# A change to a kernel

A Trainium2 kernel in raw Bass for eight cores. Each change is traced through the code before it is run; then its result is given, and at the end why.

## The inputs

From the reference program:

~~~python
D_MODEL = 1024
BATCH = 16
SEQ = 256
DEPTH = 2
DEC_BATCH = 8
DEC_SEQ = 2048
PAST_LEN = 256
EPS = 1e-6
NEG_INF = -1e30
GRID_W = 64
N_A_LAYERS = (DEPTH + 1) // 2
N_C_LAYERS = DEPTH // 2
H_A = 4
DK_A = 128
DV_A = 128
A_KEY = H_A * DK_A
A_WIDTH = H_A * DV_A
HGRN_CHUNK = 32
H_B = 8
DH_B = 64
B_WIDTH = H_B * DH_B
NA_KH = 8
NA_KW = 16
NA_COL_BLOCK = 16
NA_BAND = NA_COL_BLOCK + NA_KW
NA_N_COL_BLOCKS = GRID_W // NA_COL_BLOCK
CTX_Q_BLOCK = 128
EVEN_SPLITS = (A_KEY, A_KEY, A_KEY, A_WIDTH, A_WIDTH, B_WIDTH, B_WIDTH, B_WIDTH, B_WIDTH)
EVEN_IN = 3 * A_KEY + 2 * A_WIDTH + 4 * B_WIDTH
W_C = 1024
H_C = 8
BW_C = W_C // H_C
CONV_W = 4
RG_C = 8.0
def setup_inputs(seed: int = 0) -> dict:
    key = jax.random.key(seed)
    ks = jax.random.split(key, 24)
    def nrm(k, shape, s):
        return jax.random.normal(k, shape, jnp.float32) * s
    x_prompt = nrm(ks[0], (BATCH, SEQ, D_MODEL), 1.0)
    x_sample = nrm(ks[1], (DEC_BATCH, DEC_SEQ, D_MODEL), 1.0)
    state_hgrn = nrm(ks[2], (DEC_BATCH, N_A_LAYERS, 2, H_A, DK_A, DV_A), 0.5)
    cache_na_k = nrm(ks[3], (DEC_BATCH, N_A_LAYERS, H_B, PAST_LEN, DH_B), 1.0)
    cache_na_v = nrm(ks[4], (DEC_BATCH, N_A_LAYERS, H_B, PAST_LEN, DH_B), 1.0)
    state_rglru = nrm(ks[5], (DEC_BATCH, N_C_LAYERS, 2, W_C), 0.5)
    c = nrm(ks[6], (DEC_BATCH, D_MODEL), 1.0)
    c_ctx = nrm(ks[7], (D_MODEL,), 1.0)
    norm_gain = 1.0 + nrm(ks[8], (DEPTH, D_MODEL), 0.02)
    w_mod = nrm(ks[9], (DEPTH, D_MODEL, 3 * D_MODEL), D_MODEL ** -0.5)
    b_mod = nrm(ks[10], (DEPTH, 3 * D_MODEL), 0.02)
    w_in_even = nrm(ks[11], (N_A_LAYERS, D_MODEL, EVEN_IN), D_MODEL ** -0.5)
    w_out_even = nrm(ks[12], (N_A_LAYERS, A_WIDTH + B_WIDTH, D_MODEL), (A_WIDTH + B_WIDTH) ** -0.5)
    hgrn_lb_logits = nrm(ks[13], (2, N_A_LAYERS + 1, A_KEY), 0.5)
    hgrn_out_gain = 1.0 + nrm(ks[14], (N_A_LAYERS, H_A, DV_A), 0.02)
    na_rel_bias = nrm(ks[15], (N_A_LAYERS, H_B, 2 * NA_KH - 1, 2 * NA_KW - 1), 0.1)
    w_in_odd = nrm(ks[16], (N_C_LAYERS, D_MODEL, 2 * W_C), D_MODEL ** -0.5)
    w_out_odd = nrm(ks[17], (N_C_LAYERS, W_C, D_MODEL), W_C ** -0.5)
    conv_w = nrm(ks[18], (N_C_LAYERS, CONV_W, W_C), CONV_W ** -0.5)
    conv_b = nrm(ks[19], (N_C_LAYERS, W_C), 0.02)
    rg_gate_w = nrm(ks[20], (N_C_LAYERS, 2, 2, H_C, BW_C, BW_C), BW_C ** -0.5)
    rg_gate_b = nrm(ks[21], (N_C_LAYERS, 2, 2, W_C), 0.02)
    a_pow = jax.random.uniform(ks[22], (N_C_LAYERS, 2, W_C), jnp.float32, 0.9, 0.999)
    a_base = a_pow ** (1.0 / RG_C)
    rg_lambda = jnp.log(a_base) - jnp.log1p(-a_base)
    final_gain = 1.0 + nrm(ks[23], (D_MODEL,), 0.02)
    return {'x_prompt': x_prompt, 'x_sample': x_sample, 'state_hgrn': state_hgrn,
            'cache_na_k': cache_na_k, 'cache_na_v': cache_na_v, 'state_rglru': state_rglru,
            'c': c, 'c_ctx': c_ctx, 'norm_gain': norm_gain, 'w_mod': w_mod, 'b_mod': b_mod,
            'w_in_even': w_in_even, 'w_out_even': w_out_even, 'hgrn_lb_logits': hgrn_lb_logits,
            'hgrn_out_gain': hgrn_out_gain, 'na_rel_bias': na_rel_bias,
            'w_in_odd': w_in_odd, 'w_out_odd': w_out_odd, 'conv_w': conv_w, 'conv_b': conv_b,
            'rg_gate_w': rg_gate_w, 'rg_gate_b': rg_gate_b, 'rg_lambda': rg_lambda,
            'final_gain': final_gain}
~~~

## The kernel

This version passes the check below. Parts that the changes do not touch are left out, as marked.

~~~python
import numpy as np
import concourse.bass as bass
import concourse.mybir as mybir
from concourse.bass_utils import run_bass_kernel_spmd
F32 = mybir.dt.float32
BF16 = mybir.dt.bfloat16
AF = mybir.ActivationFunctionType
ALU = mybir.AluOpType
EPS = 1e-6
class Sig:
    def __init__(self, nc, name, book, whole):
        self.sem = nc.alloc_semaphore(name=name)
# ... lines 13 to 15 left out
    def up(self, key, by=1):
        self.n += by
        self.book[key] = self.n
        return self.sem, by
    def at(self, key):
        return self.sem, self.book[key] if self.whole else 1
# ... lines 22 to 31 left out
    def wait_ge(self, sem, value):
        k = id(sem)
        if self.seen.get(k, 0) < value:
            self.e.wait_ge(sem, value)
            self.seen[k] = value
# ... lines 37 to 42 left out
    def f32(self, n):
        n = (n + 1) // 2 * 2
        assert self.off + n <= self.n, (self.name, self.off, n, self.n)
        v = self.t[:, self.off:self.off + n]
        self.off += n
        return v
    def bf16(self, n):
        m = (n + 3) // 4 * 2
        assert self.off + m <= self.n, (self.name, self.off, m, self.n)
        v = self.t[:, self.off:self.off + m].bitcast(BF16)
        self.off += m
        return v[:, 0:n]
    def reset(self):
        self.off = 0
V_COND, V_NG, V_BMOD, V_LBL, V_OG, V_CW, V_CB, V_GB, V_LAM, V_SRG, NV = 0, 16, 32, 80, 96, 100, 132, 140, 172, 188, 204
SEQS = [(0, 2048, 0, [(0, 2048, -1)]), (2048, 512, 1, [(0, 256, 0), (256, 256, 1)])]
BANDS = [0, 8, 24, 32]
def build_once(book, whole):
    nc = bass.Bass("TRN2", target_bir_lowering=False)
    sg = Signals(nc, book, whole)
    def din(name, shape):
        return nc.dram_tensor(name, list(shape), F32, kind="ExternalInput").ap()
    def dout(name, shape):
        return nc.dram_tensor(name, list(shape), F32, kind="ExternalOutput").ap()
# ... lines 67 to 76 left out
    w_out_e = din("w_out_e", [1024, 1024])
    w_in_o = din("w_in_o", [1024, 2048])
    w_out_o = din("w_out_o", [1024, 1024])
# ... lines 80 to 84 left out
    o_rg = dout("o_rg", [2, 2, 1024])
    xres = nc.dram_tensor("xres", [2560, 1024], F32, kind="Internal").ap()
    gscr = nc.dram_tensor("gscr", [2, 128, 2048], F32, kind="Internal").ap()
    psum = nc.alloc_psum_tensor("psum", [128, 4096], F32).ap()
    banks = [psum[:, 512 * i:512 * (i + 1)] for i in range(8)]
    PA = Arena(nc, "persist", 25700)
    LA = Arena(nc, "phase", 27400)
# ... lines 92 to 96 left out
    ident_f, ones_f, masks = cst[:, 0:128], cst[:, 128:256], cst[:, 256:512].rearrange("p (d t) -> p d t", d=2)
    ident_b = PA.bf16(128)
# ... lines 99 to 111 left out
    rgfin = PA.f32(32).rearrange("p (s d c) -> p s d c", s=2, d=2)
# ... lines 113 to 123 left out
    plan = [("pre",)]
# ... lines 125 to 146 left out
    def lay(ph):
        LA.reset()
        L = NS()
        kind = ph[0]
        if kind == "pre":
            L.raw = [LA.f32(2048).rearrange("p (k n) -> p k n", k=4) for _ in range(4)]
# ... lines 153 to 160 left out
            L.xn = [LA.bf16(1024) for _ in range(8)]
            L.stats = LA.f32(40)
        if kind == "hgrn":
# ... lines 164 to 178 left out
            L.gs = [LA.bf16(512) for _ in range(5)]
            L.sq = LA.f32(512)
            L.rs = [LA.f32(512) for _ in range(2)]
            L.t1 = LA.f32(512)
            L.AB = [[LA.f32(64).rearrange("p (a n) -> p a n", a=2) for _ in range(2)] for _ in range(2)]
# ... lines 184 to 195 stand in the diff
            L.KcT = [LA.bf16(256) for _ in range(2)]
            L.Vc = [LA.bf16(512).rearrange("p (c h m) -> p c h m", c=2, h=2) for _ in range(2)]
            L.rd = LA.f32(512)
# ... lines 199 to 216 stand in the diff
    lays = [lay(ph) for ph in plan]
    def hg_units(h):
        return [(1, h, 0), (0, h, 1), (0, h, 0)]
    def hg_nb(u):
# ... lines 221 to 233 left out
    def hg_place(si, d, n):
        N = 32 if si == 0 else 8
# ... lines 236 to 301 left out
    def at_step(hp, *k):
        return 13 * hp + AT_KINDS.index(k)
# ... lines 304 to 318 left out
    def at_extra():
# ... lines 320 to 324 left out
        for hp in range(4):
# ... lines 326 to 330 left out
            else:
                N = [("N", w, i) for w in range(2) for i in range(4)]
# ... lines 333 to 356 left out
    def at_o(hh, a, j):
        return grid(banks[4 + hh])[:, 4 * (a % 2):4 * (a % 2) + 4, 16 * j:16 * j + 16]
    def rg_turn(c, d, b, gt):
        return 25 * c + (10 * d + 2 * b + gt if gt is not None else 20 + b)
    def rg_s(L, c, d):
        return L.a[(2 * c + 2) % 3] if d == 0 else L.u[(c + 1) % 2][1]
# ... lines 363 to 369 left out
    def out_turned(k):
        return banks[4 + k // 2].bitcast(BF16)[:, 512 * (k % 2):512 * (k % 2 + 1)]
    RG_BLOCKS = [slice(512 * b, 512 * (b + 1)) for b in range(5)]
    def pe_program(pe):
        q = Once(pe)
        def mm8(out, w, c0, n, rhs_of, last):
            for k in range(8):
                ins = pe.matmul(out, lhsT=w[:, k, c0:c0 + n], rhs=rhs_of(k), start=k == 0, stop=k == 7)
            ins.then_inc(*last)
        def turn_tile(p, i, L):
            q.wait_ge(*sg["xn"].at((p, i)))
            if i >= 4 and i % 4 == 0:
# ... lines 382 to 388 stand in the diff
                w = L.wm[cb % 2]
                q.wait_ge(*sg["silub"].at(0))
                q.wait_ge(*sg["wm_dve"].at((l, cb)))
                q.wait_ge(*sg["wm_act"].at((l, cb)))
                if cb < 4:
                    for jj in range(4):
# ... lines 395 to 397 left out
                        for k in range(8):
                            ins = pe.matmul(banks[2 + j % 2][:, 0:2], lhsT=w[:, k, jj * 128:(jj + 1) * 128], rhs=L.silub[:, k, :], start=k == 0, stop=k == 7)
                        ins.then_inc(*sg["mod_mm"].up((l, j)))
                else:
                    q.wait_ge(*sg["screp"].at(0))
                    for c in range(2):
                        if (l, cb) > (0, 4):
                            q.wait_ge(*sg["gate_bc"].at((l, 4, c) if cb == 5 else (0, 5, c)))
                        for k in range(8):
                            ins = pe.matmul(banks[c], lhsT=L.screp[:, k, c, :], rhs=w[:, k, :], start=k == 0, stop=k == 7)
# ... lines 408 to 507 left out
        def attn(p, L):
# ... lines 509 to 539 left out
            def S(n):
                hp, kind, i = AT_STEPS[n]
                QT, KT = L.QT[hp % 2], L.KT[hp % 2]
# ... lines 543 to 545 left out
                q.wait_ge(*sg["at_taken_dve"].at(("Q", hp, {"P": 4, "C": i, "R": i // 2}[kind])))
                if kind == "C":
                    q.wait_ge(*sg["at_taken_dve"].at(("KC", hp)))
                    for c in range(2):
                        for hh in range(2):
                            hs = slice(64 * hh, 64 * hh + 64)
                            ins = pe.matmul(banks[2 * hh + c], lhsT=L.KcT[hp % 2][hs, 128 * c:128 * (c + 1)], rhs=QT[hs, 512 * i:512 * (i + 1)], start=True, stop=True, tile_position=(64 * hh, 0))
                            if c == 1:
                                ins.then_inc(*sg["at_s"].up((n, hh)))
                elif kind == "P":
                    q.wait_ge(*sg["at_taken_dve"].at(("K", hp, 4)))
                    for seg in range(2):
                        for c in range(2):
                            for hh in range(2):
                                hs, t0, k0 = slice(64 * hh, 64 * hh + 64), 2048 + 256 * seg, 4096 + 256 * seg + 128 * c
                                ins = pe.matmul(banks[2 * hh + seg][:, 256 * c:256 * (c + 1)], lhsT=KT[hs, k0:k0 + 128], rhs=QT[hs, t0:t0 + 256], start=True, stop=True, tile_position=(64 * hh, 0))
                                if seg == 1 and c == 1:
                                    ins.then_inc(*sg["at_s"].up((n, hh)))
                else:
                    for ci, ch in enumerate(at_chunks(i)):
                        q.wait_ge(*sg["at_taken_dve"].at(("K", hp, ch // 2)))
                        for j in range(4):
                            for hh in range(2):
# ... lines 569 to 572 left out
                                if ch == at_chunks(i)[-1] and j == 3:
                                    ins.then_inc(*sg["at_s"].up((n, hh)))
            def PV(n):
# ... lines 576 to 584 left out
                for hh in range(2):
# ... lines 586 to 589 left out
                    if kind == "C":
                        for c in range(2):
                            ins = pe.matmul(banks[4 + hh], lhsT=L.Vc[hp % 2][:, c, hh, :], rhs=P[:, 512 * c:512 * (c + 1)], start=c == 0, stop=False)
                    elif kind == "P":
                        for seg in range(2):
                            for c in range(2):
                                ins = pe.matmul(banks[4 + hh][:, 256 * seg:256 * (seg + 1)], lhsT=L.Vp[:, 2 * seg + c, hh, :], rhs=P[:, 512 * seg + 256 * c:512 * seg + 256 * (c + 1)], start=c == 0, stop=c == 1)
# ... lines 597 to 604 left out
            for n in range(52):
                S(n)
                for x in AT_X[n][0]:
                    X(x)
                if n >= 1:
                    PV(n - 1)
                for x in AT_X[n][1]:
# ... lines 612 to 617 stand in the diff
                    if i >= 2:
                        q.wait_ge(*sg["out_res"].at((p, i - 2, half)))
                    for k in range(8):
                        q.wait_ge(*sg["woutg"].at((p, c, k)))
                        ins = pe.matmul(banks[2 * (i % 2) + half], lhsT=yT_all[:, k, 128 * i:128 * (i + 1)], rhs=L.woutg[c][:, k, 512 * half:512 * (half + 1)], start=k == 0, stop=k == 7)
# ... lines 623 to 628 left out
        def rg(p, L):
            turns = []
            def turn(done):
# ... lines 632 to 635 left out
                return banks[5 + n % 3]
            def xb(c, b):
# ... lines 638 to 641 left out
                mm8(banks[b], wslot["rg", c], 256 * (c // 2 % 2), 128, lambda k: hT_all[:, k, RG_BLOCKS[b]], sg["rg_xmm"].up((c, b)))
            def gates(c, d, b):
                q.wait_ge(*sg["rg_xcb"].at((c, b // 4)))
# ... lines 645 to 663 left out
        for p, ph in enumerate(plan):
# ... lines 665 to 667 left out
    def act_program(act):
        q = Once(act)
        def rms(p, i, xt, junk, ssq):
            act.activation(out=junk, in_=xt, func=AF.Square, accum_out=ssq).then_inc(*sg["ssq"].up((p, i)))
            q.wait_ge(*sg["ssq"].at((p, i)))
            act.activation(out=ssq, in_=ssq, func=AF.Sqrt, scale=1.0 / 1024, bias=EPS).then_inc(*sg["rms"].up((p, i)))
        def turned(p, l, g):
            q.wait_ge(*sg["xnT"].at((p, 4 * g + 3)))
# ... lines 676 to 699 left out
        def hgrn(p, L):
# ... lines 701 to 717 left out
            def Lf(u):
                n = 8 * hg_nb(u)
                before = hg_before(u, 1)
                for d in (1, 0):
# ... lines 722 to 727 left out
                    act.activation(out=dst, in_=halves(L.th[d][:, 0:64 * n], n), func=AF.Ln, scale=nhoml[:, d, u[1]:u[1] + 1],
                                   bias=fbias[:, d, u[1]:u[1] + 1]).then_inc(*sg["hg_ln"].up((u, d)))
# ... lines 730 to 752 left out
            def KV(si, h, d, g):
                if d == 1 and g == (3 if si == 0 else 0) and h >= 1:
                    q.wait_ge(*sg["hg_o"].at((si, h - 1, 3 if si == 0 else 0, 1)))
                for n in hg_blocks(d, g):
                    j = hg_place(si, d, n)
                    if not hg_starts(si, j):
                        if j == 0:
                            q.wait_ge(*sg["hg_Sx"].at((h, d)))
                            src = L.Sx[d]
                        else:
                            q.wait_ge(*sg["hg_N"].at((si, h, d, j - 1)))
                            src = L.N[d][(j - 1) % 2]
# ... lines 765 to 782 left out
            def S(si, h, g):
# ... lines 784 to 792 left out
                act.activation(out=L.rs[m % 2], in_=hg_bank("S", si, h, g), func=AF.Ln, scale=1.0 / 128, bias=EPS).then_inc(*sg["hg_taken_act"].up(("S", si, h, g)))
# ... lines 794 to 799 left out
        def attn(p, L):
            def X(x):
                if x[0] == "G":
                    hp, b = x[1:]
                    if hp >= 2:
                        q.wait_ge(*sg["at_y"].at(5 * (hp - 2) + 4))
                    q.wait_ge(*sg["at_x"].at(x))
                    act.activation(out=L.gs[hp % 2][:, 512 * b:512 * (b + 1)], in_=at_xbank(x), func=AF.Silu).then_inc(*sg["at_taken_act"].up(x))
# ... lines 808 to 820 left out
                elif x[0] == "N":
# ... lines 822 to 825 left out
                    act.activation(out=L.stage[n % 2], in_=at_xbank(x), func=AF.Copy).then_inc(*sg["at_taken_act"].up(x))
            def E(n, hh):
# ... lines 828 to 830 left out
                if kind == "R":
                    w = 256 * len(at_chunks(i))
                    q.wait_ge(*sg["at_add"].at((n, hh)))
                    act.activation(out=L.P[hh][n % 2][:, 0:w], in_=L.sb[hh][:, 0:w], func=AF.Exp).then_inc(*sg["at_p"].up((n, hh)))
                else:
                    q.wait_ge(*sg["at_s"].at((n, hh)))
                    act.activation(out=L.P[hh][n % 2], in_=psum[:, 1024 * hh:1024 * (hh + 1)], func=AF.Exp).then_inc(*sg["at_p"].up((n, hh)))
            def D(n):
# ... lines 839 to 842 left out
                for hh in range(2):
                    q.wait_ge(*sg["at_pv"].at((n, hh)))
                    act.activation(out=rd[64 * hh:64 * hh + 64, :], in_=banks[4 + hh][64 - 64 * hh:128 - 64 * hh, :], func=AF.Ln).then_inc(*sg["at_ln"].up((m, hh)))
# ... lines 846 to 849 left out
            for n in range(52):
# ... lines 851 to 853 left out
                E(n, 1)
                if n >= 1 and at_last(n - 1):
                    D(n - 1)
                for x in AT_X[n][1]:
# ... lines 858 to 863 stand in the diff
                if l == 0 and i >= 5 and i % 4 == 1:
                    turned(p, 1, i // 4 - 1)
            if l == 0:
                turned(p, 1, 4)
        def rg(p, L):
            def tap(c):
                xc = L.xc[c % 2]
                for s_, cols in ((0, slice(0, 2048)), (1, slice(2048, 2560))):
                    for b in (range(4) if s_ == 0 else (4,)):
                        q.wait_ge(*sg["rg_xmm"].at((c, b)))
                    if c >= 2:
                        q.wait_ge(*sg["rg_v"].at((c - 2, 1)))
                        q.wait_ge(*sg["rg_xcb"].at((c - 2, s_)))
                    act.activation(out=xc[:, cols], in_=psum[:, cols], func=AF.Identity, scale=cw[:, 2, c:c + 1],
                                   bias=vt[:, V_CB + c:V_CB + c + 1]).then_inc(*sg["rg_tap"].up((c, s_)))
            def tanh(c, d):
                a, u = L.a[(2 * c + d) % 3], L.u[c % 2][d]
                if 2 * c + d >= 3:
                    before = 2 * c + d - 3
                    q.wait_ge(*sg["rg_scan"].at((before // 2, before % 2)))
                if c >= 1:
                    q.wait_ge(*sg["rg_mul"].at((c - 1, d)))
                if c >= 2 and d == 0:
                    q.wait_ge(*sg["rg_y"].at(c - 2))
                for b in range(5):
                    for gt, dst in ((0, a), (1, u)):
                        q.wait_ge(*sg["rg_gtmm"].at((c, d, b, gt)))
                        act.activation(out=dst[:, RG_BLOCKS[b]], in_=banks[5 + rg_turn(c, d, b, gt) % 3], func=AF.Tanh, scale=0.5,
                                       bias=gbh[:, d, gt, c:c + 1]).then_inc(*sg["rg_taken"].up((c, d, b, gt)))
            def silu(c, b):
                if b == 0 and c >= 1:
                    q.wait_ge(*sg["rg_y"].at(c - 1))
                q.wait_ge(*sg["rg_gmm"].at((c, b)))
                act.activation(out=L.gs[:, RG_BLOCKS[b]], in_=banks[5 + rg_turn(c, 0, b, None) % 3], func=AF.Silu).then_inc(*sg["rg_taken"].up((c, 0, b, None)))
            def decay(c):
                for d in range(2):
                    a = L.a[(2 * c + d) % 3]
                    q.wait_ge(*sg["rg_taken"].at((c, d, 4, 1)))
                    act.activation(out=a, in_=a, func=AF.Exp, scale=cc4[:, d, c:c + 1], bias=cc4[:, d, c:c + 1]).then_inc(*sg["rg_a"].up((c, d)))
                for d in range(2):
                    q.wait_ge(*sg["rg_a"].at((c, d)))
                    if c >= 1:
                        q.wait_ge(*(sg["rg_scan"].at((c - 1, 1)) if d == 0 else sg["rg_sum"].at(c - 1)))
                    act.activation(out=rg_s(L, c, d), in_=L.a[(2 * c + d) % 3], func=AF.Square).then_inc(*sg["rg_a2"].up((c, d)))
                for d in range(2):
                    s_ = rg_s(L, c, d)
                    q.wait_ge(*sg["rg_a2"].at((c, d)))
                    act.activation(out=s_, in_=s_, func=AF.Sqrt, scale=-0.25, bias=0.25).then_inc(*sg["rg_s"].up((c, d)))
# ... lines 912 to 930 left out
        act.activation(out=cc1, in_=cc1, func=AF.Ln, bias=1.0).then_inc(*sg["cc_sp"].up(0))
        for p, ph in enumerate(plan):
            stages[ph[0]](p, *ph[1:], lays[p])
            act.drain().then_inc(*sg["phase_end"].up(("act", p)))
            act.wait_ge(sg["phase_end"].sem, 5 * (p + 1))
    def dve_program(dve):
        q = Once(dve)
        def tt(out, in0, in1, op):
            return dve.tensor_tensor(out=out, in0=in0, in1=in1, op=op)
        def ts(out, in0, s1, op0, s2=None, op1=None):
            if op1 is None:
                return dve.tensor_scalar(out=out, in0=in0, scalar1=s1, scalar2=None, op0=op0)
            return dve.tensor_scalar(out=out, in0=in0, scalar1=s1, scalar2=s2, op0=op0, op1=op1)
        def stt(out, in0, s, in1, op0, op1):
            return dve.scalar_tensor_tensor(out=out, in0=in0, scalar=s, in1=in1, op0=op0, op1=op1)
        def scan(out, d0, d1, initial):
            return dve.tensor_tensor_scan(out=out, data0=d0, data1=d1, initial=initial, op0=ALU.mult, op1=ALU.add)
        def turned(p, l, g):
            q.wait_ge(*sg["xnT"].at((p, 4 * g + 3)))
            q.wait_ge(*sg["Amod"].at(l))
            c = out_cond(4 * g)
            for k in range(4, 8):
                ins = ts(hT_all[:, k, 512 * g:512 * (g + 1)], out_turned(k), Amod[:, l, c, k:k + 1], ALU.mult, s2=fm[:, l, k, c:c + 1], op1=ALU.add)
            ins.then_inc(*sg["hT_dve"].up((p, g)))
        def scale_rows(p, i, xt, L):
            ssq, rstd = L.stats[:, 2 * i:2 * i + 1], L.stats[:, 2 * i + 1:2 * i + 2]
# ... lines 957 to 965 stand in the diff
                if n >= 2:
                    l0, cb0 = PRE_W[n - 2][1:]
                    q.wait_ge(*(sg["mod_mm"].at((l0, 4 * cb0 + 3)) if cb0 < 4 else sg["gate_mm"].at((l0, cb0, 1))))
                q.wait_ge(*sg[f"wraw{2 * (n % 2)}"].at((p, n)))
                dve.tensor_copy(out=L.wm[cb % 2][:, 0:4, :], in_=L.raw[2 * (n % 2)]).then_inc(*sg["wm_dve"].up((l, cb)))
            def take(l, cb):
                if cb < 4:
                    for j in range(4 * cb, 4 * cb + 4):
                        q.wait_ge(*sg["mod_mm"].at((l, j)))
                        ts(fm[:, l, j, :], banks[2 + j % 2][:, 0:2], bmod[:, l, j:j + 1], ALU.add).then_inc(*sg["fm"].up((l, j)))
                    if cb == 3:
                        q.wait_ge(*sg["fm"].at((l, 15)))
                        for c in range(2):
                            ins = stt(Amod[:, l, c, :], fm[:, l, 8:16, c], 1.0, ngain[:, l, :], ALU.add, ALU.mult)
# ... lines 980 to 982 left out
                if l == 1:
                    q.wait_ge(*sg["gscr"].at(0))
                for c in range(2):
                    q.wait_ge(*sg["gate_mm"].at((l, cb, c)))
                    n0 = (cb - 4) * 512
                    tt(L.gate_bc[:, c, n0:n0 + 512], banks[c], L.rowt[:, 1024 * l + n0:1024 * l + n0 + 512], ALU.add).then_inc(*sg["gate_bc"].up((l, cb, c)))
# ... lines 989 to 992 left out
            for k in range(8):
                for c in range(2):
                    ins = ts(L.screp[:, k, c, :], L.zer, siluc[:, k, c:c + 1], ALU.add)
# ... lines 996 to 1014 left out
        def hgrn(p, L):
# ... lines 1016 to 1081 left out
            def KV(si, h, d, g):
                m = hg_nth["KV", si, h, d, g]
                q.wait_ge(*sg["hg_kv"].at((m, "all")))
                for n in hg_blocks(d, g):
# ... lines 1086 to 1102 left out
                    else:
                        if j == 0:
                            q.wait_ge(*sg["hg_Sx"].at((h, d)))
                            src = L.Sx[d]
                        else:
                            src = L.N[d][(j - 1) % 2]
# ... lines 1109 to 1134 left out
        def attn(p, L):
            def X(x):
                bk = at_xbank(x)
                if x[0] in ("Q", "K"):
# ... lines 1139 to 1144 left out
                    else:
                        KT = L.KT[hp % 2][:, 1024 * b:]
# ... lines 1147 to 1152 left out
                elif x[0] == "KC":
                    hp = x[1]
                    if hp >= 2:
                        q.wait_ge(*sg["at_s"].at((at_step(hp - 2, "C", 3), 1)))
# ... lines 1157 to 1168 left out
            def A(n, hh):
# ... lines 1170 to 1172 left out
                q.wait_ge(*sg[f"bias{hp % 2}"].at(hp))
# ... lines 1174 to 1176 left out
                q.wait_ge(*sg["at_s"].at((n, hh)))
                for c0, b0, w in at_bias(i):
                    ins = tt(L.sb[hh][:, c0:c0 + w], psum[:, 1024 * hh + c0:1024 * hh + c0 + w], L.bias[hp % 2][:, hh, b0:b0 + w], ALU.add)
                ins.then_inc(*sg["at_add"].up((n, hh)))
            def Y(n):
# ... lines 1182 to 1184 left out
                if m >= 1:
                    q.wait_ge(*sg["at_y"].at(m - 1))
                for hh in range(2):
                    hs = slice(64 * hh, 64 * hh + 64)
                    tt(num[hs, :], banks[4 + hh][hs, :], L.rd[hs, :], ALU.mult).then_inc(*sg["at_num"].up((m, hh)))
                q.wait_ge(*sg["at_num"].at((m, 1)))
                q.wait_ge(*sg["at_taken_act"].at(("G", hp, 4 if m % 5 == 0 else m % 5 - 1)))
                tt(yT_all[:, 4 + hp, at_cols(m)], num, L.gs[hp % 2][:, at_cols(m)], ALU.mult).then_inc(*sg["at_y"].up(m))
# ... lines 1193 to 1204 left out
        def out(p, l, L):
            def add(i):
                q.wait_ge(*sg[f"xin{i // 2 % 3}"].at((p, i // 2)))
                xt = out_x(L, i)
                for half in range(2):
                    hsl = slice(512 * half, 512 * (half + 1))
                    q.wait_ge(*sg["out_mm"].at((p, i, half)))
                    tt(xt[:, hsl], banks[2 * (i % 2) + half], xt[:, hsl], ALU.add).then_inc(*sg["out_res"].up((p, i, half)))
            def final(i):
                xt = out_x(L, i)
                ssq, rstd = L.stats[:, 2 * i:2 * i + 1], L.stats[:, 2 * i + 1:2 * i + 2]
                q.wait_ge(*sg["rms"].at((p, i)))
                dve.reciprocal(out=rstd, in_=ssq).then_inc(*sg["rstd"].up((p, i)))
                q.wait_ge(*sg["rstd"].at((p, i)))
                stt(xt, xt, rstd, L.fg, ALU.mult, ALU.mult).then_inc(*sg["y_rows"].up((p, i)))
            def scale(i):
                if l == 1:
# ... lines 1222 to 1240 stand in the diff
        def rg(p, L):
            def taps(c):
                xc = L.xc[c % 2]
                for s_, (t0, T, n) in enumerate(((0, 2048, 1), (2048, 256, 2))):
                    xb = psum[:, t0:t0 + n * T].rearrange("p (s t) -> p s t", s=n)
                    xo = xc[:, t0:t0 + n * T].rearrange("p (s t) -> p s t", s=n)
                    q.wait_ge(*sg["rg_tap"].at((c, s_)))
                    for j, (o0, o1, i0, i1) in ((0, (2, T, 0, T - 2)), (1, (1, T, 0, T - 1)), (3, (0, T - 1, 1, T))):
                        if j:
                            q.wait_ge(*sg["rg_tap3"].at((c, s_, 0 if j == 1 else 1)))
                        ins = stt(xo[:, :, o0:o1], xb[:, :, i0:i1], cw[:, j, c:c + 1], xo[:, :, o0:o1], ALU.mult, ALU.add)
                        if j < 3:
                            ins.then_inc(*sg["rg_tap3"].up((c, s_, j)))
                    ins.then_inc(*sg["rg_xc"].up((c, s_)))
            def v(c, d):
                u = L.u[c % 2][d]
                q.wait_ge(*sg["rg_taken"].at((c, d, 4, 1)))
                q.wait_ge(*sg["rg_xc"].at((c, 1)))
# ... lines 1259 to 1264 stand in the diff
                    if d == 0:
                        ins = scan(u[:, sl], a[:, sl], u[:, sl], init)
# ... lines 1267 to 1272 stand in the diff
                tt(yT_all[:, c, :], L.u[c % 2][0], L.gs, ALU.mult).then_inc(*sg["rg_y"].up(c))
            taps(0)
            for c in range(8):
# ... lines 1276 to 1281 stand in the diff
                    taps(c + 1)
                if c >= 1:
# ... lines 1284 to 1289 stand in the diff
        dve.tensor_copy(out=ident_b, in_=ident_f).then_inc(*sg["cbf"].up(0))
        q.wait_ge(*sg["vt"].at(0))
        tt(lb, lbl[:, :, 0, :], lbl[:, :, 1, :], ALU.subtract).then_inc(*sg["lb_diff"].up(0))
        q.wait_ge(*sg["lb"].at(0))
        ts(oml, lb, -1.0, ALU.mult, s2=1.0, op1=ALU.add).then_inc(*sg["oml"].up(0))
        q.wait_ge(*sg["oml"].at(0))
        ts(homl, oml, 0.5, ALU.mult, s2=1e-30, op1=ALU.max).then_inc(*sg["homl"].up(0))
        ts(nhoml, oml, -0.5, ALU.mult).then_inc(*sg["homl"].up(1))
        ts(fbias, lb, 1.2e-7, ALU.max).then_inc(*sg["homl"].up(2))
        q.wait_ge(*sg["homl"].at(2))
        dve.reciprocal(out=rhoml, in_=homl).then_inc(*sg["hconst"].up(0))
        tt(fbias, fbias, nhoml, ALU.subtract).then_inc(*sg["hconst"].up(1))
        q.wait_ge(*sg["cc_sp"].at(0))
        ts(cc4, cc1, -4.0, ALU.mult)
        ts(gbh, gb, 0.5, ALU.mult)
        for p, ph in enumerate(plan):
            stages[ph[0]](p, *ph[1:], lays[p])
            dve.drain().then_inc(*sg["phase_end"].up(("dve", p)))
            dve.wait_ge(sg["phase_end"].sem, 5 * (p + 1))
    def pool_program(pool):
        q = Once(pool)
        nextw = [0]
        def load_w(n):
            wid, first, last, src, parts = wuses[n]
            nextw[0] = n + 1
            for c0, m, off in parts:
                pool.dma_start(out=wbuf[n % 2][:, :, off:off + m], in_=src[:, :, c0:c0 + m]).then_inc(*sg[f"w{n % 2}"].up(wid, 16))
# ... lines 1317 to 1320 left out
        def nothing(p, *a):
            pass
        def attn(p, L):
            def cached(hp):
                if hp >= 2:
                    q.wait_ge(*sg["at_x"].at(("KC", hp - 2)))
                    q.wait_ge(*sg["at_pv"].at((at_step(hp - 2, "C", 3), 1)))
# ... lines 1328 to 1362 left out
        def rg(p, L):
# ... lines 1364 to 1366 left out
                pool.dma_start(out=L.gw[c % 2], in_=gwd.rearrange("(n c) i j -> c i n j", c=8)[c]).then_inc(*sg[f"gw{c % 2}"].up(c, 16))
            def cast(c):
                for s_, cols in ((0, slice(0, 2048)), (1, slice(2048, 2560))):
                    q.wait_ge(*sg["rg_xc"].at((c, s_)))
# ... lines 1371 to 1389 stand in the diff
            for c in range(8):
                if c + 2 < 8:
                    if c >= 2:
                        q.wait_ge(*sg["rg_gmm"].at((c - 2, 4)))
# ... lines 1394 to 1408 stand in the diff
                load_w(nextw[0])
            stages[ph[0]](p, *ph[1:], lays[p])
            pool.drain().then_inc(*sg["phase_end"].up(("pool", p)))
            pool.wait_ge(sg["phase_end"].sem, 5 * (p + 1))
    def sp_program(sp):
        q = Once(sp)
        def pre(p, L):
            sp.dma_start(out=L.rowt, in_=rows[:, 0:2048]).then_inc(*sg["rowt"].up(0, 16))
            for x in PRE_STEPS:
                if x[0] == "X":
                    jp = x[1]
                    if jp >= 2:
                        q.wait_ge(*sg["xn"].at((p, 2 * jp - 3)))
                    sp.dma_start(out=L.xin[jp % 2], in_=xall[256 * jp:256 * (jp + 1), :].rearrange("(j p) n -> p j n", p=128)).then_inc(*sg[f"xin{jp % 2}"].up((p, jp), 16))
                    continue
                l, cb = x[1:]
                n = PRE_W.index(x)
                src = w_mod[l].rearrange("(k p) n -> p k n", p=128)
                for half, done in ((0, "wm_dve"), (1, "wm_act")):
# ... lines 1428 to 1430 left out
                    sp.dma_start(out=L.raw[r], in_=src[:, 4 * half:4 * half + 4, cb * 512:(cb + 1) * 512]).then_inc(*sg[f"wraw{r}"].up((p, n), 16))
                if (l, cb) == (1, 1):
                    for c in range(2):
                        q.wait_ge(*sg["gate_bc"].at((0, 5, c)))
                    sp.dma_start(out=gscr[0], in_=L.gate_bc.rearrange("p c n -> p (c n)")).then_inc(*sg["gscr"].up(0, 16))
            for c in range(2):
                q.wait_ge(*sg["gate_bc"].at((1, 5, c)))
            sp.dma_start(out=gscr[1], in_=L.gate_bc.rearrange("p c n -> p (c n)")).then_inc(*sg["gscr"].up(1, 16))
            q.wait_ge(*sg["gscr"].at(1))
        def hgrn(p, L):
            for h in range(4):
                for d in range(2):
                    if h >= 1:
                        q.wait_ge(*sg["hg_Sx"].at((h - 1, d)))
                    sp.dma_start(out=L.Sin[d], in_=st_h[d, h]).then_inc(*sg[f"S_in{d}"].up(h, 16))
                for d, seg in ((1, 1), (1, 0), (0, 0), (0, 1)):
                    q.wait_ge(*sg["hg_fin"].at((h, d, seg)))
                    sp.dma_start(out=o_sh[seg, d, h], in_=L.Sout[d][seg]).then_inc(*sg[f"o_sh{d}{seg}"].up(h, 16))
# ... lines 1449 to 1459 stand in the diff
                sp.dma_start(out=(o_k, o_v)[which][i // 2, :, (i % 2) * 128:(i % 2 + 1) * 128, :].rearrange("h t d -> t h d"),
                             in_=L.stage[n % 2].rearrange("p (h d) -> p h d", d=64)).then_inc(*sg[f"okv{n % 2}"].up((p, n), 16))
            for j in range(2):
                q.wait_ge(*sg[f"okv{j}"].at((p, 6 + j)))
# ... lines 1464 to 1470 stand in the diff
                    if l == 0:
                        q.wait_ge(*sg["xn"].at((p, 2 * jp - 5)))
# ... lines 1473 to 1494 stand in the diff
                else:
                    q.wait_ge(*sg["out_res"].at((p, 2 * jp + 1, 1)))
                sp.dma_start(out=dst[256 * jp:256 * (jp + 1), :].rearrange("(j p) n -> p j n", p=128), in_=L.xin[jp % 3]).then_inc(*sg[f"xst{jp % 3}"].up((l, jp), 16))
                if jp + 3 < 10:
                    load(jp + 3)
# ... lines 1500 to 1506 stand in the diff
        for p, ph in enumerate(plan):
            stages[ph[0]](p, *ph[1:], lays[p])
            sp.drain().then_inc(*sg["phase_end"].up(("sp", p)))
            sp.wait_ge(sg["phase_end"].sem, 5 * (p + 1))
        sp.wait_ge(*sg["o_rg"].at(0))
# ... lines 1512 to 1562 left out
def kernel(x_prompt, x_sample, state_hgrn, cache_na_k, cache_na_v, state_rglru, c, c_ctx, norm_gain,
# ... lines 1564 to 1599 left out
    R = res.results
# ... lines 1601 to 1609 left out
~~~

## The check

Each version is built for the chip and then run in the instruction-level simulator with its race detector on. The run must end, and the outputs must be finite and agree with the reference within bounds. A version can fail by a data race, a semaphore race, a deadlock, NaN or inf, wrong values, a read of memory that it has not written, or a refusal by the build. The simulator fills memory that was never written with NaN and refuses most reads of bytes that still belong to an earlier tile. The race detector takes semaphore waits and drains, with what follows from them, as order. Queue order serves between TensorE's matmuls and transposes, except in the row-tile case below; on another engine it does not order a compute instruction's write after an earlier compute instruction's read, whatever the distance. It also counts as data races, when nothing orders them, two engines on one PSUM bank and 32-partition quadrant, reads included; two matmuls from different row tiles of one tiling mode into one bank and quadrant; and two Pool instructions in which different Q7 cores both read or both write the same 16 partitions, the cores being counted from each operand's start partition. A wait on an engine's compute instruction covers its earlier compute instructions. Most reads of SBUF or PSUM bytes last written under another tensor's name are refused, padding included.

## Change 1, to the kernel above

~~~diff
--- before.py
+++ after.py
@@ -184,12 +184,13 @@
             L.dec = [[LA.f32(32) for _ in range(2)] for _ in range(2)]
             L.BH = [LA.f32(2) for _ in range(2)]
         if kind == "attn":
-            L.QT, L.gs = ([LA.bf16(2560) for _ in range(2)] for _ in range(2))
-            L.KT = [LA.bf16(4608) for _ in range(2)]
+            L.QT, L.gs, L.KT, L.bias = ([None, None] for _ in range(4))
+            for n in range(2):
+                L.QT[n], L.gs[n], L.KT[n] = LA.bf16(2560), LA.bf16(2560), LA.bf16(4608)
+                L.bias[n] = LA.f32(2 * 1280).rearrange("p (h q) -> p h q", h=2)
             L.VT = [LA.bf16(1024) for _ in range(2)]
             L.Vb = LA.bf16(8 * 4 * 256).rearrange("p (a j h m) -> p a j h m", a=8, j=4, h=2)
             L.Vp = LA.bf16(4 * 256).rearrange("p (i h m) -> p i h m", i=4, h=2)
-            L.bias = [LA.f32(2 * 1280).rearrange("p (h q) -> p h q", h=2) for _ in range(2)]
             L.sb = [LA.f32(768) for _ in range(2)]
             L.P = [[LA.bf16(1024) for _ in range(2)] for _ in range(2)]
             L.kc = [LA.bf16(256).rearrange("p (c m) -> p c m", c=2) for _ in range(2)]
@@ -199,18 +200,22 @@
             L.num = LA.f32(512)
             L.stage = [LA.f32(512) for _ in range(2)]
         if kind == "out":
+            L.gate = LA.f32(2048).rearrange("p (c n) -> p c n", c=2)
+            L.raw = [LA.f32(1024) for _ in range(8)]
             L.woutg = [LA.bf16(8 * 1024).rearrange("p (k n) -> p k n", k=8) for _ in range(2)]
-            L.raw = [LA.f32(1024) for _ in range(4)]
-            L.gate = LA.f32(2048).rearrange("p (c n) -> p c n", c=2)
             L.xin = [LA.f32(2048).rearrange("p (j n) -> p j n", j=2) for _ in range(3)]
-            L.fg = LA.f32(1024)
             L.junk = LA.bf16(1024)
-            L.xn = [LA.bf16(1024) for _ in range(8)]
             L.stats = LA.f32(40)
+            if ph[1] == 0:
+                L.xn = [LA.bf16(1024) for _ in range(4)]
+            else:
+                L.fg = LA.f32(1024)
+                L.fin = LA.f32(128)
         if kind == "rg":
             L.xc = [LA.f32(2560) for _ in range(2)]
+            L.u = [[LA.f32(2560) for _ in range(2)] for _ in range(2)]
             L.a = [LA.f32(2560) for _ in range(3)]
-            L.u = [[LA.f32(2560) for _ in range(2)] for _ in range(2)]
+            L.xc[1], L.u[0][0] = L.u[0][0], L.xc[1]
             L.xcb, L.gs = LA.bf16(2560), LA.bf16(2560)
             L.gw = [LA.bf16(512).rearrange("p (n j) -> p n j", j=128) for _ in range(2)]
         return L
@@ -382,7 +387,7 @@
                 q.wait_ge(*sg["hT_act"].at((p, i // 4 - 1)))
                 q.wait_ge(*sg["hT_dve"].at((p, i // 4 - 1)))
             for k in range(8):
-                ins = pe.transpose(out=out_turned(k)[:, 128 * (i % 4):128 * (i % 4 + 1)], in_=L.xn[i % 8][:, 128 * k:128 * (k + 1)], identity=ident_b)
+                ins = pe.transpose(out=out_turned(k)[:, 128 * (i % 4):128 * (i % 4 + 1)], in_=L.xn[i % len(L.xn)][:, 128 * k:128 * (k + 1)], identity=ident_b)
             ins.then_inc(*sg["xnT"].up((p, i)))
         def pre(p, L):
             def W(l, cb):
@@ -612,6 +617,8 @@
                     X(x)
             PV(51)
         def out(p, l, L):
+            if l == 1:
+                pe.transpose(out=banks[4][0:32, 0:128], in_=rgfin.rearrange("p s d c -> p (s d c)"), identity=ident_f).then_inc(*sg["rg_turned"].up(0))
             for i in range(20):
                 c = out_cond(i)
                 for half in range(2):
@@ -858,6 +865,9 @@
                     X(x)
             D(51)
         def out(p, l, L):
+            if l == 1:
+                q.wait_ge(*sg["rg_turned"].at(0))
+                act.activation(out=L.fin[0:32, :], in_=banks[4][0:32, 0:128], func=AF.Copy).then_inc(*sg["rg_last"].up(0))
             for i in range(20):
                 q.wait_ge(*sg["out_res"].at((p, i, 1)))
                 rms(p, i, out_x(L, i), L.junk, L.stats[:, 2 * i:2 * i + 1])
@@ -957,9 +967,9 @@
             q.wait_ge(*sg["rms"].at((p, i)))
             dve.reciprocal(out=rstd, in_=ssq).then_inc(*sg["rstd"].up((p, i)))
             q.wait_ge(*sg["rstd"].at((p, i)))
-            if i >= 8:
-                q.wait_ge(*sg["xnT"].at((p, i - 8)))
-            ts(L.xn[i % 8], xt, rstd, ALU.mult).then_inc(*sg["xn"].up((p, i)))
+            if i >= len(L.xn):
+                q.wait_ge(*sg["xnT"].at((p, i - len(L.xn))))
+            ts(L.xn[i % len(L.xn)], xt, rstd, ALU.mult).then_inc(*sg["xn"].up((p, i)))
         def pre(p, L):
             def cast(l, cb):
                 n = PRE_W.index(("W", l, cb))
@@ -1222,19 +1232,22 @@
                     final(i)
                 else:
                     scale_rows(p, i, out_x(L, i), L)
-            q.wait_ge(*sg["gate_t"].at(p))
+            def gated(c, k):
+                q.wait_ge(*sg[f"wraw{k}"].at(("out", l, k)))
+                tt(L.woutg[c][:, k, :], L.raw[k], L.gate[:, c, :], ALU.mult).then_inc(*sg["woutg"].up((p, c, k)))
+            q.wait_ge(*sg["gate_t"].at(l))
             for k in range(8):
-                q.wait_ge(*sg[f"wraw{k % 4}"].at((p, k)))
-                for c in range(2):
-                    tt(L.woutg[c][:, k, :], L.raw[k % 4], L.gate[:, c, :], ALU.mult).then_inc(*sg["woutg"].up((p, c, k)))
+                gated(0, k)
             if l == 1:
                 q.wait_ge(*sg["fg"].at(p))
             for i in range(20):
                 add(i)
                 if i >= 1:
                     scale(i - 1)
-                if l == 0 and i >= 6 and i % 4 == 2:
+                if l == 0 and i >= 5 and i % 4 == 1:
                     turned(p, 1, i // 4 - 1)
+                if i in (2, 3, 4, 6, 7, 8, 10, 11):
+                    gated(1, (2, 3, 4, 6, 7, 8, 10, 11).index(i))
             scale(19)
             if l == 0:
                 turned(p, 1, 4)
@@ -1259,6 +1272,9 @@
                 stt(u, u, 1.0, L.xc[c % 2], ALU.add, ALU.mult).then_inc(*sg["rg_v"].up((c, d)))
             def scans(c, d):
                 a, u = L.a[(2 * c + d) % 3], L.u[c % 2][d]
+                q.wait_ge(*sg["rg_v"].at((c, d)))
+                q.wait_ge(*sg["rg_s"].at((c, d)))
+                tt(u, u, rg_s(L, c, d), ALU.mult).then_inc(*sg["rg_mul"].up((c, d)))
                 q.wait_ge(*sg["rg_mul"].at((c, d)))
                 for t0, T, init in ((0, 2048, srg[:, d, c:c + 1]), (2048, 256, 0.0), (2304, 256, 0.0)):
                     sl = slice(t0, t0 + T)
@@ -1267,6 +1283,14 @@
                     else:
                         ins = scan(u[:, sl][:, ::-1], a[:, sl][:, ::-1], u[:, sl][:, ::-1], init)
                 ins.then_inc(*sg["rg_scan"].up((c, d)))
+            def total(c):
+                for d in range(2):
+                    q.wait_ge(*sg["rg_scan"].at((c, d)))
+                    last = L.u[c % 2][d][:, 2048:2560].rearrange("p (s t) -> p s t", s=2)[:, :, 255 if d == 0 else 0]
+                    ins = dve.tensor_copy(out=rgfin[:, :, d, c], in_=last)
+                ins.then_inc(*sg["rg_fin"].up(c))
+                q.wait_ge(*sg["rg_fin"].at(c))
+                tt(L.u[c % 2][0], L.u[c % 2][0], L.u[c % 2][1], ALU.add).then_inc(*sg["rg_sum"].up(c))
             def y(c):
                 q.wait_ge(*sg["rg_sum"].at(c))
                 q.wait_ge(*sg["rg_taken"].at((c, 0, 4, None)))
@@ -1276,6 +1300,7 @@
                 if c >= 1:
                     scans(c - 1, 0)
                     scans(c - 1, 1)
+                    total(c - 1)
                 v(c, 0)
                 v(c, 1)
                 if c + 1 < 8:
@@ -1284,6 +1309,7 @@
                     y(c - 1)
             scans(7, 0)
             scans(7, 1)
+            total(7)
             y(7)
         stages = dict(pre=pre, hgrn=hgrn, attn=attn, out=out, rg=rg)
         q.wait_ge(*sg["cst"].at(0))
@@ -1371,19 +1397,6 @@
                     if c >= 1:
                         q.wait_ge(*sg["rg_gtmm"].at((c - 1, 1, 4, 1)))
                     pool.tensor_copy(out=L.xcb[:, cols], in_=L.xc[c % 2][:, cols]).then_inc(*sg["rg_xcb"].up((c, s_)))
-            def mul(c, d):
-                u = L.u[c % 2][d]
-                q.wait_ge(*sg["rg_v"].at((c, d)))
-                q.wait_ge(*sg["rg_s"].at((c, d)))
-                pool.tensor_tensor(out=u, in0=u, in1=rg_s(L, c, d), op=ALU.mult).then_inc(*sg["rg_mul"].up((c, d)))
-            def total(c):
-                for d in range(2):
-                    q.wait_ge(*sg["rg_scan"].at((c, d)))
-                    last = L.u[c % 2][d][:, 2048:2560].rearrange("p (s t) -> p s t", s=2)[:, :, 255 if d == 0 else 0]
-                    ins = pool.tensor_copy(out=rgfin[:, :, d, c], in_=last)
-                ins.then_inc(*sg["rg_fin"].up(c))
-                q.wait_ge(*sg["rg_fin"].at(c))
-                pool.tensor_tensor(out=L.u[c % 2][0], in0=L.u[c % 2][0], in1=L.u[c % 2][1], op=ALU.add).then_inc(*sg["rg_sum"].up(c))
             gates(0)
             gates(1)
             cast(0)
@@ -1394,15 +1407,8 @@
                     load_w(worder["rg", c + 2])
                 if c >= 1 and c + 1 < 8:
                     gates(c + 1)
-                if c >= 1:
-                    mul(c - 1, 0)
-                    mul(c - 1, 1)
-                    total(c - 1)
                 if c + 1 < 8:
                     cast(c + 1)
-            mul(7, 0)
-            mul(7, 1)
-            total(7)
         stages = dict(pre=pre, hgrn=hgrn, attn=attn, out=nothing, rg=rg)
         for p, ph in enumerate(plan):
             while nextw[0] < len(wuses) and (nextw[0] < 2 or wuses[nextw[0] - 2][2] < p) and p >= 1:
@@ -1449,11 +1455,22 @@
             for d in range(2):
                 for seg in range(2):
                     q.wait_ge(*sg[f"o_sh{d}{seg}"].at(3))
+        def load_gate(l):
+            sp.dma_start(out=lays[plan.index(("out", l))].gate.rearrange("p c n -> p (c n)"), in_=gscr[l]).then_inc(*sg["gate_t"].up(l, 16))
+        def load_wout(l, k):
+            src = (w_out_e, w_out_o)[l]
+            sp.dma_start(out=lays[plan.index(("out", l))].raw[k], in_=src[k * 128:(k + 1) * 128, :]).then_inc(*sg[f"wraw{k}"].up(("out", l, k), 16))
         def attn(p, L):
             for hp in range(4):
                 if hp >= 2:
                     q.wait_ge(*sg["at_add"].at((at_step(hp - 2, "R", 7), 1)))
                 sp.dma_start(out=L.bias[hp % 2], in_=pm[:, hp * 2560:(hp + 1) * 2560].rearrange("p (h q) -> p h q", h=2)).then_inc(*sg[f"bias{hp % 2}"].up(hp, 16))
+            q.wait_ge(*sg["at_s"].at((at_step(2, "R", 7), 1)))
+            q.wait_ge(*sg["at_add"].at((at_step(2, "R", 7), 1)))
+            q.wait_ge(*sg["at_y"].at(14))
+            load_gate(0)
+            for k in range(5):
+                load_wout(0, k)
             for n in range(8):
                 which, i = n // 4, n % 4
                 q.wait_ge(*sg["at_taken_act"].at(("N", which, i)))
@@ -1464,7 +1481,6 @@
         def out(p, l, L):
             src = xall if l == 0 else xres
             dst = xres if l == 0 else y_all
-            wsrc = w_out_e if l == 0 else w_out_o
             def load(jp):
                 if jp >= 3:
                     q.wait_ge(*sg[f"xst{jp % 3}"].at((l, jp - 3)))
@@ -1473,22 +1489,16 @@
                 if l == 1:
                     q.wait_ge(*sg[f"xst{jp % 3}"].at((0, jp)))
                 sp.dma_start(out=L.xin[jp % 3], in_=src[256 * jp:256 * (jp + 1), :].rearrange("(j p) n -> p j n", p=128)).then_inc(*sg[f"xin{jp % 3}"].up((p, jp), 16))
-            sp.dma_start(out=L.gate.rearrange("p c n -> p (c n)"), in_=gscr[l]).then_inc(*sg["gate_t"].up(p, 16))
-            for k in range(8):
-                if k >= 4:
-                    q.wait_ge(*sg["woutg"].at((p, 1, k - 4)))
-                sp.dma_start(out=L.raw[k % 4], in_=wsrc[k * 128:(k + 1) * 128, :]).then_inc(*sg[f"wraw{k % 4}"].up((p, k), 16))
-                if k == 3:
-                    load(0)
+            for k in range(5 if l == 0 else 3, 8):
+                load_wout(l, k)
+            load(0)
             if l == 1:
                 sp.dma_start(out=L.fg, in_=rows[:, 2048:3072]).then_inc(*sg["fg"].up(p, 16))
             load(1)
             load(2)
             if l == 1:
-                for s_ in range(2):
-                    for d in range(2):
-                        sp.dma_start(out=o_rg[s_, d].rearrange("(c p o) -> p c o", p=128, o=1), in_=rgfin[:, s_, d, :].unsqueeze(2),
-                                     allow_slow_non_contiguous=True).then_inc(*sg["o_rg"].up(0, 16))
+                q.wait_ge(*sg["rg_last"].at(0))
+                sp.dma_start(out=o_rg.rearrange("s d (c p) -> (s d c) p", p=128), in_=L.fin[0:32, :]).then_inc(*sg["o_rg"].up(0, 16))
             for jp in range(10):
                 if l == 1:
                     q.wait_ge(*sg["y_rows"].at((p, 2 * jp + 1)))
@@ -1500,7 +1510,12 @@
             for jp in range(7, 10):
                 q.wait_ge(*sg[f"xst{jp % 3}"].at((l, jp)))
         def rg(p, L):
-            pass
+            q.wait_ge(*sg["rg_v"].at((6, 1)))
+            q.wait_ge(*sg["rg_xcb"].at((6, 1)))
+            q.wait_ge(*sg["rg_y"].at(6))
+            load_gate(1)
+            for k in range(3):
+                load_wout(1, k)
         stages = dict(pre=pre, hgrn=hgrn, attn=attn, out=out, rg=rg)
         sp.dma_start(out=cst, in_=consts).then_inc(*sg["cst"].up(0, 16))
         sp.dma_start(out=vt, in_=vecs).then_inc(*sg["vt"].up(0, 16))
~~~

### Trace

1. Hunks in order.
   - Attn layout: QT, gs, KT and bias interleaved per parity.
   - Out layout: `gate` first, eight `raw`; `xn` cut to 4 (l=0), `fg` and `fin` (l=1).
   - Rg layout: `u` before `a`, with `xc[1]` and `u[0][0]` swapped.
   - PE `turn_tile`: index modulo `len(L.xn)`. PE out: a transpose of `rgfin` into bank 4, `rg_turned`.
   - ACT out: copy of bank 4 to `fin`, `rg_last`.
   - DVE: `scale_rows` modulo; `gated`; `turned` at i%4==1; the multiply and `total` come from Pool.
   - Pool: `mul` and `total` removed.
   - SP: prefetch of gate and raw in attn (k 0–4) and rg (k 0–2); one `o_rg` store.

2. Space, in fp32 columns of 27400. Out: gate 0–2048, raw 2048–10240, woutg to 18432, xin to 24576, junk to 25088, stats to 25128. For l=0, four xn of 512 end at 27176; for l=1, fg and fin end at 26280. The l=0 total leaves 224 columns (896 bytes). Rg: nine tiles of 2560 give 23040, xcb and gs 25600, gw 26112. Attn is only reordered. All fit.

3. What does the attn prefetch overwrite? Parity 0 takes QT 0–1280, gs 1280–2560, KT 2560–4864 and bias 4864–7424. `load_gate(0)` writes 0–2048 and raw[0..4] writes 2048–7168: parity 0 only, whose last user is hp=2.

4. Are all hp=2 uses finished? `Y` takes G block 4 at `m % 5 == 0` and block m%5-1 afterwards, so P is first and the last query block, with R 7, is last; at_y 14 is hp 2's last. The SP waits are `at_s` of (R 7, hh 1), `at_add` of the same, and `at_y` 14.
   - PE matmuls complete in program order, so the first covers reads of QT[0] and KT[0].
   - The second covers DVE's bias reads and its earlier Q and K writes.
   - The third covers gs reads, and ACT's Silu writes through the `at_taken_act` waits in `Y`.
   - Pair 3 uses parity 1. The bias DMA for hp=2 landed before `A` passed its bias wait. These bytes are free.

5. Can those SP waits deadlock with the stage stores, which come after them? ACT's third N copy needs a stage slot that SP must store first. The printed `else: N = [...]` suggests the N units stand in the last pair, beside steps 39–51, and `D(38)` runs at step 39. Two N copies can go without a store. Their exact places are in left-out lines; eight over thirteen steps do not suggest three ahead of `D(38)`. No cycle is shown.

6. Rg prefetch: gate covers 0–2048 of xc[0] (0–2560), and raw[0..2] covers 2048–5120. After the swap u[0][0] stands at 2560–5120, so only xc[0] and u[0][0] are hit. Their last user is c=6. `rg_v` (6,1) closes DVE's reads of xc[0], `rg_xcb` (6,1) closes Pool's, and `rg_y` 6 closes the last read of u[0][0]. For c=7, `rg_s` d=1 is u[0][1] at 7680 and up, untouched; taps(7) uses xc[1]. raw[3] starts at 5120, which is xc[1], and is loaded only in the out phase, past the barrier.

7. Semaphores wraw{k} and gate_t: each has one DMA per out phase. The pre uses were consumed by DVE and ACT before later barriers, and l=0's by `gated(0,k)` before the l=1 increments in rg. Two DMAs never share one count in flight. `gscr` is complete in HBM because SP waits on `gscr` at the end of pre.

8. `gated`: `woutg` counts c=0, k 0–7 first, then c=1. At i=2,3,4,6,7,8,10,11 DVE makes c=1. The prompt starts at column 2048, tile 16, where PE waits `woutg` (p,1,k); DVE finished at i=11 without needing tile 16. raw and gate are never rewritten in the phase, so the late reads are sound.

9. Four xn buffers: `scale_rows(i)` waits xnT(i-4). With turn_tile trailing by t iterations (left out), turn_tile(j) follows matmul j+t, which needs out_res(j+t-2). DVE at iteration i has done add(i) and wants xnT(i-5), so t up to 7 is live.
   `turned` at i=5 wants xnT(3), thus out_res(1+t), with add(5) done: t up to 4. The middle, i=13, wants xnT(11); the last, i=17, xnT(15), the same distance. The former placement at i=6 required t at least 2, because turn_tile(4) waits hT_dve(0) and DVE needed out_mm(6) first. ACT already stands at i%4==1. A short trail satisfies all; the exact t is unseen.

10. DVE recurrence: `scans` waits `rg_v` and `rg_s`, multiplies, increments rg_mul, waits it, then scans. `total` waits both rg_scan, copies the ends into rgfin, waits rg_fin (closing the write of u after the copies' reads), and adds; `y` waits rg_sum. The Trainium skill warns that DVE queue order does not protect a read after a write; each such pair has a wait.
    The scan's write of u after the multiply's read is closed by rg_mul as well.

11. Does ACT still see its reuse order? tanh(c,d) waits rg_mul(c-1,d), and rg_scan of the use three earlier for `a`. decay's squares wait rg_scan(c-1,1), whose tile a[(2c-1)%3] equals a[(2c+2)%3], and rg_sum(c-1) for u[(c+1)%2][1]. For c=1, d=1: u[0][1] is freed by total(0). DVE needs rg_s(c-1) before v(c), as before when scans waited on Pool's product, so no new cycle arises. Trip c=0 has no scans; the tail does scans(7), total(7), y(7).

12. Pool without mul/total: the waits gone are rg_v, rg_s, rg_scan and rg_fin. `cast` keeps rg_xc for its source and rg_gtmm(c-1,1,4,1) for xcb; gates keep their own lines. Neither touches u or rgfin. rg_mul, rg_fin and rg_sum have DVE as sole incrementer.

13. New transpose: rgfin is [128,32] fp32, written on all 32 columns by total(0..7) before the barrier. The output is fp32 [32,128] in bank 4, which the skill allows for an fp32 transpose. Out l=1 matmuls use banks 0–3 and there is no turn_tile, so nothing collides in bank 4. ident_f was loaded under cst, ordered through DVE's wait and the barriers. ACT waits rg_turned; SP waits rg_last. Row s*16+d*8+c matches `(s d c) p`, so o_rg[s,d,128c+p] = rgfin[p,s,d,c]. `fin[0:32]` is written before it is stored. At l=1 `scale` takes `final`, so the absent `L.xn` is not used.

14. Weighed: no certain fault appears. The riskiest new access is the attn prefetch over QT/gs/KT/bias of parity 0, closed by `q.wait_ge(*sg["at_y"].at(14))` with the at_s and at_add waits. What is left is unseen placement of N units and of turn_tile, which could only deadlock. The forecast is that the version should pass.

Verdict before the run: it passes the check (chance of passing: 88 in 100).

### Result

The version passed the check. It also gave the right result on a Trainium2 chip.

## Why change 1 passed

A near version deadlocked:

~~~text
DeadlockException: Deadlock detected!
simulate(): machine quiescent with 5 timeline(s) still parked — deadlock:
  Core 0: DVE waits for SP, SP waits for DVE.
  Core 0: DVE is stuck at I-10619 (EventSemaphore, just before kernel.py:980): wraw0 (Sem208) is 16 and must be >= 112. SP I-13831 (DMACopy, kernel.py:1437) would add 16, but comes 1 instruction after I-13830, where SP is stuck; 6 more instructions would add to it.
  Core 0: SP is stuck at I-13830 (EventSemaphore, just before kernel.py:1437): wm_dve (Sem102) is 0 and must be >= 1. DVE I-10620 (TensorCopy, kernel.py:980) would add 1, but comes 1 instruction after I-10619, where DVE is stuck; 11 more instructions would add to it.
[cut]
~~~

From that version to this one:

~~~diff
--- before.py
+++ after.py
@@ -1234,5 +1234,5 @@
                     scale_rows(p, i, out_x(L, i), L)
             def gated(c, k):
-                q.wait_ge(*sg[f"wraw{k}"].at((l, k)))
+                q.wait_ge(*sg[f"wraw{k}"].at(("out", l, k)))
                 tt(L.woutg[c][:, k, :], L.raw[k], L.gate[:, c, :], ALU.mult).then_inc(*sg["woutg"].up((p, c, k)))
             q.wait_ge(*sg["gate_t"].at(l))
@@ -1460,5 +1460,5 @@
         def load_wout(l, k):
             src = (w_out_e, w_out_o)[l]
-            sp.dma_start(out=lays[plan.index(("out", l))].raw[k], in_=src[k * 128:(k + 1) * 128, :]).then_inc(*sg[f"wraw{k}"].up((l, k), 16))
+            sp.dma_start(out=lays[plan.index(("out", l))].raw[k], in_=src[k * 128:(k + 1) * 128, :]).then_inc(*sg[f"wraw{k}"].up(("out", l, k), 16))
         def attn(p, L):
             for hp in range(4):
~~~

The place where this most easily breaks is the bookkeeping of the reused `wraw` semaphores. `up` does `self.book[key] = self.n`, and `at` gives back `self.book[key]`; the later `up` under one key on one semaphore overwrites the earlier count. That rule is in the code.

The pre phase increments `wraw0` under `(p, n)`, with p = 0. The near version incremented it again from `load_wout` under `(l, k)`, so `(0, 0)` named both the first weight load of pre and the first of out.

The message fits. Six even n, of twelve blocks, use `wraw0` in pre, 6 × 16 = 96 (twelve is read from two layers of six blocks). The out load for l = 0 brings it to 112. The first `cast` asked for `at((p, n))`, was given 112 instead of 16, and DVE stopped with the semaphore at 16. SP could not reload that buffer until `wm_dve` reached 1, which DVE's next instruction would have raised.

The message's one plus six further increments agree: five more in pre and two for out. In the passing version both `load_wout` and `gated` use `("out", l, k)`, which no pre key equals, so the first wait is for 16.

The trace in hindsight. The forecast was right. Steps 3, 4, 6, 10 and 11 close the prefetch and recurrence risks with printed lines; their offsets recount, as do the space sums of step 2.

Step 7 looked at the semaphores that the near version broke, but only at counts: "each has one DMA per out phase". It did not compare the keys of `up` in pre and in out, so the risk shown by the near run went unexamined. Collisions under the near keys were at `wraw0` and, likely, `wraw3`.

Steps 4 and 5 (order of attention units), 8 (`out_cond`) and 9 (PE's trail t) rested partly on left-out lines. The pass settles that none deadlocks or races in the simulator; the chip run gave the right result.

To carry over. When a change gives an existing semaphore new increments in another phase and counts are looked up by key, compare the new keys with every key that semaphore already has: an equal tuple makes an early wait ask for a late count.
